# A change to a kernel

A Trainium2 kernel in raw Bass. Each change is traced through the code before it is run; then its result is given, and at the end why.

## The inputs

From the reference program:

~~~python
D_MODEL = 1024
BATCH = 1
SEQ = 1024
DEPTH = 1
DEC_BATCH = 1
DEC_SEQ = 32
PAST_LEN = 2048
CHUNK = 64
N_META = 16
D_LRU = 512
LRU_BLOCKS = 8
LRU_BLOCK = D_LRU // LRU_BLOCKS
CONV_W = 4
LRU_C = 8.0
MLSTM_HEADS = 4
MLSTM_HEAD_DIM = 128
D_MLSTM = MLSTM_HEADS * MLSTM_HEAD_DIM
D_MIX = D_LRU + D_MLSTM
D_IN = 2 * D_LRU + 4 * D_MLSTM + 2 * MLSTM_HEADS
PEER_HEADS = 8
PEER_KEYS = 128
PEER_EXPERTS = PEER_KEYS * PEER_KEYS
PEER_QDIM = 256
PEER_HALF = PEER_QDIM // 2
PEER_TOPK = 16
PEER_BLOCK = 128
EPS = 1e-6
kernel_name = 'hymba_rglru_mlstm_peer_stream_step'
~~~

The reference program's inputs, by name, type and shape:

~~~text
x_prompt: float32 [1, 1024, 1024]
x_sample: float32 [1, 32, 1024]
state_conv: float32 [1, 1, 3, 512]
state_lru: float32 [1, 1, 512]
state_mlstm_c: float32 [1, 1, 4, 128, 128]
state_mlstm_n: float32 [1, 1, 4, 128]
state_mlstm_m: float32 [1, 1, 4]
meta_tokens: float32 [16, 1024]
w_in: float32 [1, 1024, 3080]
b_gates: float32 [1, 8]
conv_w: float32 [1, 4, 512]
conv_b: float32 [1, 512]
lru_wa: float32 [1, 8, 64, 64]
lru_ba: float32 [1, 512]
lru_wx: float32 [1, 8, 64, 64]
lru_bx: float32 [1, 512]
lru_lambda: float32 [1, 512]
mlstm_norm: float32 [1, 512]
w_out: float32 [1, 1024, 1024]
norm_mix: float32 [1, 1024]
norm_ffn: float32 [1, 1024]
peer_wq: float32 [1, 1024, 2048]
peer_keys1: float32 [1, 128, 128]
peer_keys2: float32 [1, 128, 128]
peer_u: float32 [1, 16384, 1024]
peer_v: float32 [1, 16384, 1024]
norm_final: float32 [1024]
~~~

## The kernel

This version passes the check below. Parts that the changes do not touch are left out, as marked.

~~~python
import numpy as np
import concourse.bass as bass
from concourse import mybir
from contextlib import ExitStack
D_MODEL = 1024
SEQ = 1024
SAMPLE = 32
META = 16
D_LRU = 512
HEADS = 4
HEAD = 128
CONV_W = 4
D_IN = 2 * D_LRU + 4 * HEADS * HEAD + 2 * HEADS
PEER_HEADS = 8
TOPK = 16
P = 128
CM = D_MODEL // P
FT = D_LRU // P
BLOCKS = SEQ // P
EPS = 1e-6
GELU_CUBIC = 0.044715
GELU_SCALE = -2.0 * (2.0 / np.pi) ** 0.5
COPIES = P // SAMPLE
RING = 10
SETS = 8
LAG = TOPK + 2
GROUPS = P // SAMPLE
QUERY_SLOTS = 5
VECS = 5 * FT + CM
MASKED = -1.0e30
HEAD_TICKS = TOPK
BLOCK_TICKS = PEER_HEADS * HEAD_TICKS
COPY_LAG = 2
QUERY_TICKS = 7
T_PICK = 10
T_NORM, T_XT, T_XT_OUT = 30, 35, 36
T_RESIDUAL = LAG + GROUPS
PARTS = (0, 2, 4, 5)
WIDE_PARTS = (0, 2, 3, 5)
OUT_PARTS = WIDE_PARTS + tuple(7 + t for t in WIDE_PARTS)
T_XL, T_GATES, T_GL, T_Q, T_K, T_V, T_O = 37, 43, 45, 52, 59, 66, 73
T_CONV = 44
T_ROWS = 46
T_GELU = 51
T_LRU = 55
T_CHUNK = 74
T_OUT = 91
T_NORM2 = 105
T_QUERY0 = 110
T_MIXER = T_NORM
T_SAMPLE_Q = 30
MIXER_PACE = 5
MIXER_LEAD = 3
def spread(ap, axis, n):
    shape = list(ap.shape)
    shape[axis] = n
    return ap.to_broadcast(shape)
def is_count(v, number):
    return isinstance(v, int) and v == number
def program(nc, x_prompt, x_sample, meta, w_in, vecs, conv_w, b_gates, lru_wa, lru_wx, w_out, ffn_row, final_row,
            wq, keys, peer_u, peer_v, conv0, lru0, c0, m0, y_prompt, y_sample, conv_out, lru_out, c_out, m_out):
    fp32, u32 = mybir.dt.float32, mybir.dt.uint32
    ALU, ACT, AX = mybir.AluOpType, mybir.ActivationFunctionType, mybir.AxisListType
    ctx = ExitStack()
    with ctx:
        def sb(name, shape, dt=fp32):
            return ctx.enter_context(nc.sbuf_tensor(name, shape, dt))
        def sem(name):
            return ctx.enter_context(nc.semaphore(name))
# ... lines 70 to 96 left out
        wv = sb("wv", [P, SETS, SAMPLE])
        idxv = sb("idxv", [P, P], u32)
        coefv = sb("coefv", [P, P])
        ef = sb("ef", [P, TOPK])
        takes = sb("takes", [P, GROUPS, P])
        h = sb("h", [P, D_MODEL])
        xn = sb("xn", [P, D_MODEL])
        xT = sb("xT", [P, CM, P])
        xl = sb("xl", [P, FT, CONV_W - 1 + P])
        G = sb("G", [P, FT, P])
# ... lines 107 to 111 left out
        C = sb("C", [P, HEADS, HEAD + 1])
# ... lines 113 to 130 left out
        t2 = xn[:, 512:1024].rearrange("p (f t) -> p f t", f=FT)
        ba, bx, lam, mnorm, convb = (slice(FT * a, FT * a + FT) for a in range(5))
        nmix = slice(5 * FT, 5 * FT + CM)
        wq_buf = [qk, t34]
        q2 = G
# ... lines 136 to 145 left out
        BOTH = SAMPLE + META
        def wq_s(ft):
            return ring[:, ft % QUERY_SLOTS, :].rearrange("p (c t) -> p c t", c=CM)
        acc = ctx.enter_context(nc.psum_tensor("acc", [P, D_MODEL], fp32))
        xcur = ctx.enter_context(nc.psum_tensor("xcur", [P, D_MODEL], fp32))
        bank = [ctx.enter_context(nc.psum_tensor(f"bank{b}", [P, 512], fp32)) for b in range(4)]
        bA, bB, bC, bD = bank
        def by4(b):
            return b[:, :].rearrange("p (f t) -> p f t", f=FT)
        def pair(b):
            return b[:, 0:2 * (HEAD + 1)].rearrange("p (h e) -> p h e", h=2)
# ... lines 157 to 176 left out
        s_wv, s_vsum, s_acc0 = sem("s_wv"), sem("s_vsum"), sem("s_acc0")
        s_idx_ps, s_idxv, s_coef_ps, s_coefv, s_takes = sem("s_idx_ps"), sem("s_idxv"), sem("s_coef_ps"), sem("s_coefv"), sem("s_takes")
        s_acc_out, s_rstd_y, s_y = sem("s_acc_out"), sem("s_rstd_y"), sem("s_y")
        s_xn, s_xt_ps, s_xt = sem("s_xn"), sem("s_xt_ps"), sem("s_xt")
# ... lines 181 to 195 left out
        def streams_before(b):
            return 0 if b is None else b + 1
        def experts_before(b):
            return 0 if b is None else b * P + SAMPLE
        def heads_before(b):
            return 0 if b is None else b * PEER_HEADS + SAMPLE // TOPK
        def n_experts(b):
            return SAMPLE if b is None else P
        def column(b, e):
            return P - SAMPLE + e if b is None else e
        def slots_of(places):
            turns = -(-places // RING)
            short = turns * RING - places
            table, used = [], [0] * RING
            for turn in range(turns):
                cut = (turn + 1) * short // turns - turn * short // turns
                for slot in range(RING - cut):
                    table.append((slot, used[slot]))
                    used[slot] += 1
            return table
        def uses(table, slot):
            return sum(1 for taken, _ in table if taken == slot)
        LEAD = 2 * SAMPLE + LAG
# ... lines 219 to 237 left out
        def group_column(j):
            head, k, g = j // TOPK, j % TOPK // GROUPS, j % GROUPS
            return TOPK * head + GROUPS * g + k
        def spread_bank(tick):
            return bD if 64 <= tick < 72 else bC if 80 <= tick < 104 else bB
        def spread_of(b):
            return b[:, 0:GROUPS * TOPK].rearrange("p (g j) -> p g j", g=GROUPS)
        def query_start(head):
            return T_QUERY0 + QUERY_TICKS * head
        def spread_tick(head):
            return query_start(head) + T_PICK - BLOCK_TICKS
        def rows_count(name):
            return ("xl", "gates", "gl", "q", "k").index(name) + 1
        def projected(v):
            return 1 if is_count(v, 0) or is_count(v, 1) else v
        def tokens_of(v, n):
            return slice(SAMPLE, SAMPLE + n) if is_count(v, 1) else slice(0, n)
        def looped(v):
            return v > 2
# ... lines 257 to 260 left out
            def load_win(g):
                lo, hi = 512 * g, min(512 * g + 512, D_IN)
                sp.dma_start(win[:, :, lo:hi], w_cols[:, :, lo:hi]).then_inc(s_win[g], 16)
            def held():
                sp.sem_inc(s_sp_turn, 1)
            def load_wq(b, tiles):
                for ft in tiles:
                    if ft < 2:
                        sp.wait_ge(s_ym_ps, streams_before(b) + 1)
                    else:
                        sp.wait_ge(s_qp_ps, b * 16 + ft - 1)
                    held()
                    sp.dma_start(wq_buf[ft % 2][:, :, :], wq[ft]).then_inc(s_wq[ft % 2], 16)
            def store_states(stream, v, w):
                sp.wait_ge(s_lru, v + 1)
                sp.dma_start(conv_out[stream], xl[:, :, 0:CONV_W - 1]).then_inc(s_state_out, 16)
                sp.dma_start(lru_out[stream], hst[:, :]).then_inc(s_state_out, 16)
                sp.wait_ge(s_c, v + 1)
                sp.dma_start(c_out[stream], C[:, :, :]).then_inc(s_state_out, 16)
                sp.dma_start(m_out[stream], mst[:, :]).then_inc(s_state_out, 16)
            def store_y(b, dst):
                sp.wait_ge(s_y, streams_before(b) + 1)
                held()
                sp.dma_start(dst, xn[0:n_experts(b), :]).then_inc(s_y_out, 16)
            def load_x(b, block):
                sp.wait_ge(s_xcur, streams_before(b))
                held()
                sp.wait_ge(s_y_out, 16 * b)
                held()
                sp.dma_start(xn[:, :], block).then_inc(s_x, 16)
# ... lines 291 to 332 left out
        def _(pool):
# ... lines 334 to 352 left out
            U, V = 0, 1
            def gathers(order, held):
# ... lines 355 to 357 left out
                for which, b, e in order:
                    if which == U and e % TOPK == 0:
                        pool.wait_ge(s_sel, heads_before(b) + e // TOPK + 1)
                    if which == V and b is not None and e % TOPK == 0:
                        pool.wait_ge(s_idxv, b * PEER_HEADS + e // TOPK + 1)
                    slot, _ = row_of(which, b, e)
                    old = last.get(slot)
# ... lines 365 to 377 left out
            def side_by_side(b, ticks):
                return [x for t in ticks for x in ((U, b, t), (V, b, t - LAG))]
            def over(b):
                last = (None, SAMPLE - LAG) if is_count(b, 0) else (b - 1, P - LAG)
                return [x for t in range(LAG) for x in ((U, b, t), (V, last[0], last[1] + t))]
# ... lines 383 to 390 left out
        def _(pe):
            def mm(out, lhsT, rhs, start=True, stop=True):
                return nc.tensor.matmul(out, lhsT, rhs, start=start, stop=stop)
            def project(out, lo, width, n):
                for c in range(CM):
                    last = mm(out, win[:, c, lo:lo + width], xT[:, c, 0:n], start=c == 0, stop=c == CM - 1)
                return last
            def project_rows(out, lo, width, n):
                for c in range(CM):
                    last = mm(out, xT[:, c, 0:n], win[:, c, lo:lo + width], start=c == 0, stop=c == CM - 1)
                last.then_inc(s_rows_ps, 1)
            def project_part(v, n, b, lo, part, name):
                if n == P:
                    return project(by4(b)[:, part, 0:n], lo + P * part, P, n)
                if part == 0 and v == 0:
                    project_rows(b[0:BOTH, :], lo, 512, BOTH)
                if part == FT - 1:
                    pe.wait_ge(s_rowbuf, rows_count(name))
                    mine = tokens_of(v, n)
                    for f in range(FT):
                        last = nc.tensor.transpose(by4(b)[:, f, 0:n], rowbuf[name][mine, P * f:P * f + P], ident[mine, mine])
                    return last
            def mixer(v, w, n, full, tick, b=None):
# ... lines 414 to 437 left out
                if tick == T_GATES:
                    pe.wait_ge(s_win[6], 16)
                    if b is not None:
                        pe.wait_ge(s_idxv, b * PEER_HEADS + PEER_HEADS)
                        pe.wait_ge(s_coefv, b * PEER_HEADS + 2)
                    if n == P:
# ... lines 444 to 596 left out
            def query(b, head, step):
                half, part = divmod(step, 2)
                if not 0 <= step < 4:
                    return
                ft = 2 * head + half
                if part == 0:
                    if ft == 0:
                        pe.wait_ge(s_x2, streams_before(b) + 1)
                    if ft >= 2:
                        pe.wait_ge(s_q2, b * 16 + ft - 1)
                    pe.wait_ge(s_wq[half], b * 128 + 16 * head + 16)
                    for c in range(CM):
                        last = mm(bank[2 + half][:, 0:P], wq_buf[half][:, c, :], xT[:, c, :], start=c == 0, stop=c == CM - 1)
                    last.then_inc(s_qp_ps, 1)
                else:
                    if half == 0 and head >= 1:
                        pe.wait_ge(s_topk, heads_before(b) + head)
                    pe.wait_ge(s_q2, b * 16 + ft + 1)
                    mm(bA[:, P * half:P * half + P], q2[:, half, :], keysT[:, half, :]).then_inc(s_score, 1)
            def query_sample(tick):
                ft = tick - T_SAMPLE_Q
                if 0 <= ft < 2 * PEER_HEADS:
                    if ft == 0:
                        pe.wait_ge(s_x2, 1)
                    pe.wait_ge(s_wq_s[ft % QUERY_SLOTS], ft // QUERY_SLOTS * 16 + 16)
                    group, at = divmod(ft, 2 * COPIES)
                    q, half = divmod(at, 2)
                    out = acc[SAMPLE * q:SAMPLE * q + SAMPLE, 512 * group + P * half:512 * group + P * half + P]
                    for c in range(CM):
                        last = mm(out, xT_s[:, c, :], wq_s(ft)[:, c, :], start=c == 0, stop=c == CM - 1)
                    last.then_inc(s_qs_tile, 1)
                for group in range(2):
                    if tick == T_SAMPLE_Q + 8 * group + 9:
                        pe.wait_ge(s_qrow, group + 1)
                        for half in range(2):
                            last = nc.tensor.transpose(acc[:, 512 * group + 256 + P * half:512 * group + 256 + P * half + P],
                                                       qrow_s[:, P * half:P * half + P], ident[:, :])
                        last.then_inc(s_qs_ps, 1)
                    if tick == T_SAMPLE_Q + 8 * group + 11:
                        pe.wait_ge(s_q2s, group + 1)
                        for half in range(2):
                            last = mm(acc[:, 512 * group + P * half:512 * group + P * half + P], q2_s[:, half, :], keysT[:, half, :])
                        last.then_inc(s_score_s, 1)
            def take_up(b):
                n = n_experts(b)
                pe.wait_ge(s_h2, streams_before(b) + 1)
                pe.wait_ge(s_topk, 2)
                for half in range(2):
                    last = mm(acc[0:n, 512 * half:512 * half + 512], ident[0:n, 0:n], h[0:n, 512 * half:512 * half + 512], stop=False)
                last.then_inc(s_acc0, 1)
            def add_residual(b, tick):
                g = tick - T_RESIDUAL
                if not 0 <= g < GROUPS:
                    return
                if g == 0:
                    pe.wait_ge(s_h2, streams_before(b) + 1)
                for half in range(2):
                    lo = SAMPLE * ((g + GROUPS // 2 * half) % GROUPS)
                    last = mm(acc[lo:lo + SAMPLE, 512 * half:512 * half + 512], ident[:, SAMPLE * g:SAMPLE * g + SAMPLE],
                              h[:, 512 * half:512 * half + 512], start=False, stop=False)
                if g == GROUPS - 1:
                    last.then_inc(s_acc0, 1)
            def spread_rows(out, values, done):
                for g in range(GROUPS):
                    last = mm(spread_of(out)[:, g, :], takes[:, g, :], values)
                last.then_inc(done, 1)
            def spread_choice(b, head):
                if is_count(b, 0) and head == 0:
                    pe.wait_ge(s_takes, 1)
                pe.wait_ge(s_sel, heads_before(b) + head + 1)
                at = spread_tick(head)
                if at >= 2:
                    copied = b * PEER_HEADS + (at - 2) // TOPK
                else:
                    copied = (b - 1) * PEER_HEADS + (min(at, 0) + BLOCK_TICKS - 2) // TOPK
                if copied > 0:
                    pe.wait_ge(s_coefv, copied)
                spread_rows(bB, ef[:, :], s_idx_ps)
            def spread_coef(b, g, tick, more):
                pe.wait_ge(s_coef, heads_before(b) + g + 1)
                if spread_bank(tick) is bB:
                    at = TOPK * g + TOPK + 1
                    seen = sum(1 for head in range(PEER_HEADS) if spread_tick(head) <= at)
                    if b < BLOCKS - 1:
                        seen += sum(1 for head in range(PEER_HEADS) if spread_tick(head) + BLOCK_TICKS <= at)
                    pe.wait_ge(s_idxv, b * PEER_HEADS + seen)
                if more:
                    if tick == 3 * TOPK + 1:
                        pe.wait_ge(s_mrow, b + 4)
                    if tick == 4 * TOPK + 1:
                        pe.wait_ge(s_q, b + 3)
                    if tick == 5 * TOPK + 1:
                        pe.wait_ge(s_p, b + 3)
                if g or not is_count(b, 0):
                    pe.wait_ge(s_coefv, b * PEER_HEADS + g)
                spread_rows(spread_bank(tick), coef[:, TOPK * g:TOPK * g + TOPK], s_coef_ps)
# ... lines 693 to 706 left out
            def beside(b, tick, more):
                for head in range(PEER_HEADS):
                    query(b, head, tick + BLOCK_TICKS - query_start(head))
                    if tick == spread_tick(head):
                        spread_choice(b, head)
                if tick % TOPK == 1 and tick > TOPK:
                    spread_coef(b, tick // TOPK - 1, tick, more)
                if more:
                    mixer(b + 3, b + 2, P, True, tick, b)
                    for head in range(PEER_HEADS):
                        query(b + 1, head, tick - query_start(head))
                        if tick - BLOCK_TICKS == spread_tick(head):
                            spread_choice(b + 1, head)
# ... lines 720 to 725 left out
            for step in range(LAG + MIXER_LEAD):
                if MIXER_LEAD <= step < SAMPLE - LAG + MIXER_LEAD:
                    expert_sum(None, step - MIXER_LEAD)
                for t in range(T_MIXER + MIXER_PACE * step, T_MIXER + MIXER_PACE * (step + 1)):
                    mixer(2, 1, P, True, t)
                    for head in range(PEER_HEADS):
                        if t < BLOCK_TICKS:
                            query(0, head, t - query_start(head))
                        if t < BLOCK_TICKS and t - BLOCK_TICKS == spread_tick(head):
                            spread_choice(0, head)
            for tick in range(LAG):
                expert_sum(None, SAMPLE - LAG + tick)
                beside(0, tick, False)
            for b in range(BLOCKS - 1):
                for tick in range(LAG, BLOCK_TICKS):
                    expert_sum(b, tick - LAG)
                    add_residual(b, tick)
# ... lines 743 to 748 left out
            b = BLOCKS - 1
            for tick in range(LAG, BLOCK_TICKS):
                expert_sum(b, tick - LAG)
                add_residual(b, tick)
# ... lines 753 to 758 left out
        def _(act):
            count = [0]
            def link(ins):
                count[0] += 1
                ins.then_inc(s_act, 1)
                act.wait_ge(s_act, count[0])
            def restart():
                act.sem_clear(s_act)
                count[0] = 0
            def a(out, in_, func, **kw):
                return nc.scalar.activation(out, in_, func, **kw)
            def rstd(n, col, width):
                link(a(stat[0:n, col + 1:col + 2], stat[0:n, col:col + 1], ACT.Ln, scale=1.0 / width, bias=eps[0:n, :]))
                return a(stat[0:n, col + 2:col + 3], stat[0:n, col + 1:col + 2], ACT.Exp, scale=-0.5)
            def logistic(t, bias):
                link(a(t, t, ACT.Ln, bias=bias))
                return a(t, t, ACT.Exp, scale=-1.0)
            def rows_out(b, width, name):
                act.wait_ge(s_rows_ps, rows_count(name))
                a(rowbuf[name][0:BOTH, :], b[0:BOTH, 0:width], ACT.Copy).then_inc(s_rowbuf, 1)
            def mixer(v, w, n, full, tick):
                m = BOTH if is_count(v, 0) else n
                if is_count(v, 0):
                    if tick == T_XL:
                        rows_out(bA, 512, "xl")
                    if tick == T_GATES:
                        rows_out(bB, 2 * HEADS, "gates")
                    if tick == T_GL:
                        rows_out(bC, 512, "gl")
# ... lines 788 to 791 left out
                if full and tick == T_NORM:
# ... lines 793 to 796 left out
                    link(a(junk, xn[0:m, :], ACT.Square, accum_out=stat[0:m, 0:1]))
                    a(h[0:n, :], xn[0:n, :], ACT.Copy)
                    link(rstd(m, 0, D_MODEL))
                    a(xn[0:m, :], xn[0:m, :], ACT.Copy, scale=stat[0:m, 2:3]).then_inc(s_xn, 1)
                if full and tick == T_XT_OUT:
                    act.wait_ge(s_small, 64)
                    act.wait_ge(s_xt_ps, projected(v))
                    for c in range(CM):
                        last = a(xT[:, c, 0:m], by4(bank[2 + c // 4])[:, c % 4, 0:m], ACT.Copy, scale=vec[:, nmix][:, c:c + 1])
                    last.then_inc(s_xt, 1)
                if tick == T_XL + 5:
# ... lines 808 to 811 left out
                    act.wait_ge(s_xl_ps, v + 1)
                    a(xl[:, :, CONV_W - 1:CONV_W - 1 + n], by4(bA)[:, :, 0:n], ACT.Copy).then_inc(s_xl, 1)
                if tick == T_ROWS - 1:
                    act.wait_ge(s_g_ps, v + 1)
                    if looped(v):
                        act.wait_ge(s_sel, w * PEER_HEADS - 6)
                    act.wait_ge(s_setup, 1)
                    a(rows[0][:, 0:n], bB[0:HEADS, P:P + n], ACT.Identity, scale=-1.0, bias=nbf[:, :]).then_inc(s_fneg, 1)
                if tick == T_ROWS + 1:
                    act.wait_ge(s_fabs, v + 1)
                    link(a(rows[1][:, 0:n], rows[1][:, 0:n], ACT.Exp, scale=-1.0))
                    a(rows[1][:, 0:n], rows[1][:, 0:n], ACT.Ln, bias=1.0).then_inc(s_fln, 1)
                if full and tick == T_GELU:
                    act.wait_ge(s_gl_ps, w + 1)
                    a(G[:, :, 0:n], by4(bC)[:, :, 0:n], ACT.Copy)
                    a(t3[:, :, 0:n], by4(bC)[:, :, 0:n], ACT.Square).then_inc(s_gl, 1)
                if full and tick == T_GELU + 2:
# ... lines 829 to 836 left out
                if full and tick == T_Q + 6:
                    act.wait_ge(s_q_ps, w + 1)
                    a(qT[:, :, 0:n], by4(bD)[:, :, 0:n], ACT.Copy).then_inc(s_q, 1)
                if tick == T_K + 7:
                    act.wait_ge(s_k_ps, v + 1)
                    a(kT[:, :, 0:n], by4(bC)[:, :, 0:n], ACT.Copy, scale=float(HEAD) ** -0.5).then_inc(s_k, 1)
                if tick == T_LRU + 1:
                    act.wait_ge(s_ri_ps, v + 1)
                    for f in range(FT):
                        a(t1[:, f, 0:n], by4(bA)[:, f, 0:n], ACT.Exp, scale=-1.0, bias=neg[:, f:f + 1])
                    for f in range(FT):
                        last = a(t2[:, f, 0:n], by4(bB)[:, f, 0:n], ACT.Exp, scale=-1.0, bias=neg[:, FT + f:FT + f + 1])
                    last.then_inc(s_ri_exp, 1)
                if tick == T_LRU + 3:
# ... lines 851 to 858 left out
                if full and tick == T_V + 6:
                    act.wait_ge(s_v_ps, projected(v))
                    a(vt[0:m, :, 0:HEAD], by4(bB)[0:m, :, :], ACT.Copy).then_inc(s_v, 1)
                if tick == T_LRU + 12:
                    act.wait_ge(s_m2, v + 1)
                    link(a(t1[:, :, 0:n], t1[:, :, 0:n], ACT.Ln))
                    a(t1[:, :, 0:n], t1[:, :, 0:n], ACT.Exp, scale=0.5).then_inc(s_mult, 1)
                if tick == T_V + 5:
                    act.wait_ge(s_cols_ps, v + 1)
                    a(cols[tokens_of(v, n), 0:3, :], bD[tokens_of(v, n), 0:12].rearrange("p (a h) -> p a h", a=3), ACT.Copy)
                    a(cols[:, 4, :], bD[:, 16:20], ACT.Copy).then_inc(s_cols, 1)
                if full and tick == T_CHUNK + 2:
                    act.wait_ge(s_wmask, w + 1)
# ... lines 872 to 887 left out
                if full and tick == T_OUT - 1:
                    act.wait_ge(s_ym_ps, w + 1)
                    for f in range(HEADS):
                        last = a(xc[:, f, 0:n], by4(bC)[:, f, 0:n], ACT.Copy, scale=vec[:, mnorm][:, f:f + 1])
                    last.then_inc(s_ymT, 1)
                if full and tick == T_NORM2 + 1:
# ... lines 894 to 896 left out
                if full and tick == T_NORM2 + 4:
                    act.wait_ge(s_x2_ps, w + 1)
                    to = xT_s if is_count(v, 0) else xT
                    a(to[:, 0:4, 0:n], by4(bC)[:, :, 0:n], ACT.Copy)
                    a(to[:, 4:8, 0:n], by4(bD)[:, :, 0:n], ACT.Copy).then_inc(s_x2, 1)
            def weigh(hh, chosen):
                act.wait_ge(s_gmax, chosen)
                g = gate[:, TOPK * hh:TOPK * hh + TOPK]
                a(g, g, ACT.Exp, bias=gmax[:, hh:hh + 1], accum_out=gsum[:, hh:hh + 1]).then_inc(s_gate, 1)
            def query(b, head, step):
                half = (step - 1) // 2
                if step in (1, 3):
                    ft = 2 * head + half
                    act.wait_ge(s_qp_ps, b * 16 + ft + 1)
                    if ft >= 2:
                        act.wait_ge(s_score, b * 16 + ft - 1)
                    a(q2[:, half, :], bank[2 + half][:, 0:P], ACT.Copy).then_inc(s_q2, 1)
                if step == 8:
                    weigh(head, heads_before(b) + head + 1)
            def query_sample(tick):
                for group in range(2):
                    if tick == T_SAMPLE_Q + 8 * group + 8:
                        act.wait_ge(s_qs_tile, 8 * group + 8)
                        a(qrow_s, acc[:, 512 * group:512 * group + 256], ACT.Copy).then_inc(s_qrow, 1)
                    if tick == T_SAMPLE_Q + 8 * group + 10:
                        act.wait_ge(s_qs_ps, group + 1)
                        a(q2_s[:, :, :], acc[:, 512 * group + 256:512 * group + 512].rearrange("p (f t) -> p f t", f=2),
                          ACT.Copy).then_inc(s_q2s, 1)
                    if tick == T_SAMPLE_Q + 8 * group + 15:
                        weigh(PEER_HEADS - 2 + group, group + 1)
            def take_over(b):
                act.wait_ge(s_xn2, streams_before(b) + 1)
                act.wait_ge(s_x2, streams_before(b) + 1)
                if b is None:
                    for q in range(COPIES):
                        last = a(xcur[SAMPLE * q:SAMPLE * q + SAMPLE, :], xn[0:SAMPLE, :], ACT.Copy)
                else:
                    act.wait_ge(s_dot, experts_before(b))
                    last = a(xcur[:, :], xn[:, :], ACT.Copy)
                last.then_inc(s_xcur, 1)
            def gelu_exp(b, g):
                act.wait_ge(s_arg, heads_before(b) + g + 1)
                act.wait_ge(s_gate, heads_before(b) + g + 1)
                hh = column(b, TOPK * g) // TOPK
                total = gsum[:, hh:hh + 1]
                link(a(gl_a[:, :], gl_a[:, :], ACT.Exp, scale=GELU_SCALE * GELU_CUBIC))
                link(a(gl_a[:, :], gl_a[:, :], ACT.Ln, scale=total, bias=total))
                a(gl_a[:, :], gl_a[:, :], ACT.Exp, scale=-1.0).then_inc(s_gexp, 1)
            def spread_coef(b, g, tick):
                act.wait_ge(s_coef_ps, b * PEER_HEADS + g + 1)
                act.wait_ge(s_wv, experts_before(b))
                for q in range(COPIES):
                    mine = slice(SAMPLE * q, SAMPLE * q + SAMPLE)
                    last = a(coefv[mine, TOPK * g:TOPK * g + TOPK].rearrange("p (g k) -> p g k", g=GROUPS),
                             spread_of(spread_bank(tick))[mine, :, GROUPS * q:GROUPS * q + GROUPS], ACT.Copy)
                last.then_inc(s_coefv, 1)
            def weights(b, j):
                if b is None:
                    if j % TOPK == 0:
                        act.wait_ge(s_coef, heads_before(b) + j // TOPK + 1)
                    at = coef[:, column(b, j):column(b, j) + 1]
                else:
                    if j % TOPK == 0:
                        act.wait_ge(s_coefv, b * PEER_HEADS + j // TOPK + 1)
                    at = coefv[:, group_column(j):group_column(j) + 1]
                if b is not None or j >= SETS:
                    act.wait_ge(s_vsum, experts_before(b) + j - SETS + 1)
                a(wv[:, j % SETS, :], rep[:, :], ACT.Copy, scale=at).then_inc(s_wv, 1)
            def take_sums(b):
                n = n_experts(b)
                act.wait_ge(s_vsum, experts_before(b) + n)
                y = xn[0:n, :]
                if b is None:
                    last = a(y, acc[0:n, :], ACT.Copy)
                else:
                    a(y[:, 0:512], acc[:, 0:512], ACT.Copy)
                    for to, of in ((0, 64), (64, 0)):
                        last = a(y[to:to + 64, 512:1024], acc[of:of + 64, 512:1024], ACT.Copy)
                last.then_inc(s_acc_out, 1)
            def square_sums(b):
                n = n_experts(b)
                y = xn[0:n, :]
                junk = xc[:, :, :].rearrange("p f t -> p (f t)")[0:n, :]
                act.wait_ge(s_acc_out, streams_before(b) + 1)
                link(a(junk, y[:, 0:512], ACT.Square, accum_out=stat[0:n, 8:9]))
                link(a(junk, y[:, 512:1024], ACT.Square, accum_out=stat[0:n, 7:8]))
                link(a(stat[0:n, 6:7], stat[0:n, 7:8], ACT.Identity, bias=stat[0:n, 8:9]))
                rstd(n, 6, D_MODEL).then_inc(s_rstd_y, 1)
            def finish(b, tick):
                done = b - 1 if b else None
                if tick == LAG:
                    restart()
                if tick == LAG + 1:
                    square_sums(done)
            def beside(b, tick, more):
                for head in range(PEER_HEADS):
                    query(b, head, tick + BLOCK_TICKS - query_start(head))
                if tick % TOPK == 1 and tick > TOPK:
                    spread_coef(b, tick // TOPK - 1, tick)
                if more:
                    mixer(b + 3, b + 2, P, True, tick)
                    for head in range(PEER_HEADS):
                        query(b + 1, head, tick - query_start(head))
            nc.scalar.preload_act_table_set("natural_log_exp_and_others")
            act.wait_ge(s_const, 6)
            act.wait_ge(s_setup_a, 1)
            a(sp_t[:, 1, :], sp_t[:, 1, :], ACT.Exp, scale=-1.0).then_inc(s_setup_e, 1)
            act.wait_ge(s_setup_e, 1)
            a(sp_t[:, 2, :], sp_t[:, 1, :], ACT.Ln, bias=1.0).then_inc(s_setup_l, 1)
            for tick in range(T_MIXER, BLOCK_TICKS):
                mixer(0, 0, SAMPLE, True, tick)
            take_over(None)
            for g in range(GROUPS):
                last = a(takes[:, g, :].rearrange("p (q t) -> p q t", q=COPIES),
                         spread(ident[:, SAMPLE * g:SAMPLE * g + SAMPLE].unsqueeze(1), 1, COPIES), ACT.Copy)
            last.then_inc(s_takes, 1)
            for tick in range(T_MIXER, BLOCK_TICKS):
                mixer(1, 1, META, False, tick)
                query_sample(tick)
            for step in range(LAG + MIXER_LEAD):
                if step == MIXER_LEAD:
                    gelu_exp(None, 0)
                if MIXER_LEAD <= step < SAMPLE - LAG + MIXER_LEAD:
                    weights(None, step - MIXER_LEAD)
                for t in range(T_MIXER + MIXER_PACE * step, T_MIXER + MIXER_PACE * (step + 1)):
                    mixer(2, 1, P, True, t)
                    for head in range(PEER_HEADS):
                        if t < BLOCK_TICKS:
                            query(0, head, t - query_start(head))
            take_over(0)
            gelu_exp(None, 1)
            for tick in range(LAG):
                weights(None, SAMPLE - LAG + tick)
                if tick == LAG - 1:
                    take_sums(None)
                if tick == TOPK:
                    gelu_exp(0, 0)
                beside(0, tick, False)
            for b in range(BLOCKS - 1):
                for tick in range(LAG, BLOCK_TICKS):
                    if tick % TOPK == 0:
                        gelu_exp(b, tick // TOPK - 1)
                    weights(b, tick - LAG)
                    finish(b, tick)
                    beside(b, tick, True)
                take_over(b + 1)
                for tick in range(LAG):
                    if tick == 0:
                        gelu_exp(b, PEER_HEADS - 1)
                    if tick == TOPK:
                        gelu_exp(b + 1, 0)
# ... lines 1048 to 1053 left out
            b = BLOCKS - 1
            for tick in range(LAG, BLOCK_TICKS):
                if tick % TOPK == 0:
                    gelu_exp(b, tick // TOPK - 1)
# ... lines 1058 to 1069 left out
        def _(dve):
            count = [0]
            def link(ins):
                count[0] += 1
                ins.then_inc(s_dve, 1)
                dve.wait_ge(s_dve, count[0])
                return ins
            def held():
                dve.sem_inc(s_dve_turn, 1)
            def restart():
                dve.sem_clear(s_dve)
                count[0] = 0
            tt, ts, stt = dve.tensor_tensor, dve.tensor_scalar, dve.scalar_tensor_tensor
            def setup():
                dve.wait_ge(s_small, 64)
                link(ts(sp_t[:, 0, :], vec[:, lam], -1.0, None, ALU.mult))
                stt(sp_t[:, 1, :], sp_t[:, 0, :], -1.0, sp_t[:, 0, :], ALU.mult, ALU.max).then_inc(s_setup_a, 1)
                ts(neg[:, :], vec[:, 0:2 * FT], -1.0, None, ALU.mult)
                ts(nbf[:, :], bg[:, 1:2], -1.0, None, ALU.mult)
                dve.wait_ge(s_setup_l, 1)
                e, ln, z, z2, p = (sp_t[:, k, :] for k in (1, 2, 3, 4, 5))
                link(ts(z, e, 2.0, None, ALU.add))
                link(dve.reciprocal(z, z))
                link(tt(z, z, e, ALU.mult))
                link(tt(z2, z, z, ALU.mult))
                link(ts(p, z2, 1.0 / 7, 1.0 / 5, ALU.mult, ALU.add))
                link(tt(p, p, z2, ALU.mult))
                link(ts(p, p, 1.0 / 3, None, ALU.add))
                link(tt(p, p, z2, ALU.mult))
                link(ts(p, p, 1.0, 2.0, ALU.add, ALU.mult))
                link(tt(p, p, z, ALU.mult))
                link(ts(z2.bitcast(u32), e, 0.2, None, ALU.is_lt))
                link(dve.copy_predicated(ln, z2.bitcast(u32), p))
                link(stt(ln, sp_t[:, 0, :], 0.0, ln, ALU.max, ALU.add))
                ts(decay_c[:, 0:FT], ln, -8.0, None, ALU.mult)
                ts(decay_c[:, FT:2 * FT], ln, 16.0, None, ALU.mult).then_inc(s_setup, 1)
            def top16(values, work, out_v, out_i):
                link(dve.max(out_v[:, 0:8], values))
                link(dve.match_replace(work, out_v[:, 0:8], values, -3.0e38))
                link(dve.max(out_v[:, 8:16], work))
                dve.max_index(out_i[:, 0:8], out_v[:, 0:8], values)
                return link(dve.max_index(out_i[:, 8:16], out_v[:, 8:16], work))
            def choose(scores, temp, hh, chosen, step):
                less, sums = temp[:, 0:TOPK * TOPK], temp[:, TOPK * TOPK:2 * TOPK * TOPK]
                square = [P, 2, TOPK, TOPK]
                hits = temp.rearrange("p (w k j) -> p w k j", w=2, k=TOPK)
                mine = slice(TOPK * hh, TOPK * hh + TOPK)
                if step == 0:
                    top16(scores[0], less[:, 0:P], tops[:, 0, :], topi[:, 0, :])
                if step == 1:
                    top16(scores[1], less[:, P:2 * P], tops[:, 1, :], topi[:, 1, :])
                    tt(sums.rearrange("p (a b) -> p a b", a=TOPK), spread(tops[:, 0, :].unsqueeze(2), 2, TOPK),
                       spread(tops[:, 1, :].unsqueeze(1), 1, TOPK), ALU.add).then_inc(s_topk, 1)
                best, among = gate[:, mine], ci[:, 0, :]
                if step == 2:
                    dve.wait_ge(s_topk, chosen)
                    held()
                    link(dve.max(best[:, 0:8], sums))
                    link(dve.match_replace(less, best[:, 0:8], sums, -3.0e38))
                    link(dve.max(best[:, 8:16], less))
                if step == 3:
                    dve.max_index(among[:, 0:8], best[:, 0:8], sums)
                    link(dve.max_index(among[:, 8:16], best[:, 8:16], less))
                    ts(gmax[:, hh:hh + 1], best[:, 0:1], -1.0, None, ALU.mult).then_inc(s_gmax, 1)
                    ts(ci[:, 1, :], among, 4, None, ALU.logical_shift_right)
                    link(ts(ci[:, 2, :], among, TOPK - 1, None, ALU.bitwise_and))
                if step == 4:
                    link(tt(hits, ci[:, 1:3, :].unsqueeze(3).to_broadcast(square),
                            iota[:, :].unsqueeze(1).unsqueeze(1).to_broadcast(square), ALU.is_equal))
                    link(tt(hits, hits, topi[:, :, :].unsqueeze(2).to_broadcast(square), ALU.mult))
                if step == 5:
                    link(dve.tensor_reduce(eh[:, :, :], hits, AX.X, ALU.add))
                    link(stt(ef[:, :], eh[:, 0, :], float(P), eh[:, 1, :], ALU.mult, ALU.add))
                    dve.tensor_copy(idx[:, mine], ef[:, :]).then_inc(s_sel, 1)
            def query(b, head, step):
                step -= 4
                if not 0 <= step < 6:
                    return
                if step == 0:
                    dve.wait_ge(s_score, b * 16 + 2 * head + 2)
                    held()
                if step == 5:
                    if head >= PEER_HEADS - SAMPLE // TOPK:
                        dve.wait_ge(s_vsum, SAMPLE)
                pair_of = [bA[:, P * half:P * half + P] for half in range(2)]
                choose(pair_of, choice, head, heads_before(b) + head + 1, step)
            def spread_choice(b, head):
                dve.wait_ge(s_idx_ps, b * PEER_HEADS + head + 1)
                for q in range(COPIES):
                    mine = slice(SAMPLE * q, SAMPLE * q + SAMPLE)
                    last = dve.tensor_copy(idxv[mine, TOPK * head:TOPK * head + TOPK].rearrange("p (g k) -> p g k", g=GROUPS),
                                           spread_of(bB)[mine, :, GROUPS * q:GROUPS * q + GROUPS])
                last.then_inc(s_idxv, 1)
            def query_sample(tick):
                for group in range(2):
                    step = tick - (T_SAMPLE_Q + 8 * group + 12)
                    if 0 <= step < 6:
                        if step == 0:
                            dve.wait_ge(s_score_s, group + 1)
                        pair_of = [acc[:, 512 * group + P * half:512 * group + P * half + P] for half in range(2)]
                        choose(pair_of, choice_s, PEER_HEADS - 2 + group, group + 1, step)
            def mixer(v, w, n, full, tick):
                if tick in (T_CONV, T_CONV + 1):
                    if tick == T_CONV:
                        dve.wait_ge(s_xl, v + 1)
                    for j in range(CONV_W // 2):
                        j += CONV_W // 2 * (tick - T_CONV)
                        for f in range(FT):
                            src = xl[:, f, j:j + n]
                            if j == 0:
                                last = ts(xc[:, f, 0:n], src, cw[:, f, 0:1], vec[:, convb][:, f:f + 1], ALU.mult, ALU.add)
                            else:
                                last = stt(xc[:, f, 0:n], src, cw[:, f, j:j + 1], xc[:, f, 0:n], ALU.mult, ALU.add)
                        if j < CONV_W - 1:
# ... lines 1184 to 1192 left out
                if tick == T_ROWS + 2:
                    dve.wait_ge(s_fln, v + 1)
                    link(stt(rows[1][:, 0:n], rows[0][:, 0:n], 0.0, rows[1][:, 0:n], ALU.max, ALU.add))
                    link(dve.tensor_tensor_scan(rows[2][:, 0:n], ones4[:, 0:n], rows[1][:, 0:n], 0.0, ALU.mult, ALU.subtract))
                    link(stt(rows[3][:, 0:n], bB[0:HEADS, 0:n], bg[:, 0:1], rows[2][:, 0:n], ALU.add, ALU.subtract))
                    link(dve.tensor_tensor_scan(rows[4][:, 0:n], rows[3][:, 0:n], rows[3][:, 0:n], mst[:, :], ALU.max, ALU.max))
                    ts(rows[5][:, 0:n], rows[4][:, 0:n], -1.0, None, ALU.mult)
# ... lines 1200 to 1248 left out
                if tick == T_V + 7:
                    dve.wait_ge(s_kt_ps, v + 1)
                    dve.wait_ge(s_cols, v + 1)
                    mine = tokens_of(v, n)
                    tt(kw[mine, :, :], by4(bC)[mine, :, :], spread(cols[mine, 2, :].unsqueeze(2), 2, HEAD), ALU.mult).then_inc(s_kw, 1)
                if full and tick == T_CHUNK + 1:
                    dve.wait_ge(s_bc_ps, w + 1)
                    tt(t3[0:n, :, 0:n], by4(bA)[0:n, :, 0:n], spread(mask[0:n, 0:n].unsqueeze(1), 1, HEADS), ALU.add).then_inc(s_wmask, 1)
                    dve.wait_ge(s_q, w + 1)
                    tt(t2[:, :, 0:n], by4(bB)[:, :, 0:n], qT[:, :, 0:n], ALU.mult).then_inc(s_qd, 1)
                if full and tick == T_CHUNK + 5:
                    dve.wait_ge(s_w, w + 1)
# ... lines 1261 to 1307 left out
            def dot(b, e):
                slot, arrived = row_of(0, b, e)
                if e == 0:
                    dve.wait_ge(s_xcur, streams_before(b) + 1)
                dve.wait_ge(s_row[slot], arrived)
                row = ring[:, slot, :]
                stt(row, row, 1.0, xcur[:, :], ALU.mult, ALU.mult, accum_out=dots[:, column(b, e):column(b, e) + 1]).then_inc(s_dot, 1)
            def gelu_arg(b, g):
                first = column(b, TOPK * g)
                d = dots[:, first:first + TOPK]
                dve.wait_ge(s_dot, experts_before(b) + TOPK * g + TOPK)
                link(tt(gl_a[:, :], d, d, ALU.mult))
                link(stt(gl_a[:, :], gl_a[:, :], 1.0 / GELU_CUBIC, d, ALU.add, ALU.mult))
                ts(gl_a[:, :], gl_a[:, :], -25.5 / GELU_CUBIC, None, ALU.max).then_inc(s_arg, 1)
                dve.wait_ge(s_gate, heads_before(b) + g + 1)
                link(tt(gl_b[:, :], d, gate[:, first:first + TOPK], ALU.mult))
            def coefficients(b, g):
                dve.wait_ge(s_gexp, heads_before(b) + g + 1)
                tt(coef[:, column(b, TOPK * g):column(b, TOPK * g) + TOPK], gl_a[:, :], gl_b[:, :], ALU.mult).then_inc(s_coef, 1)
            def dots_of(b, e):
                dot(b, e)
                if e % TOPK == TOPK - 1:
                    gelu_arg(b, e // TOPK)
            def finish(b):
                n = n_experts(b)
                dve.wait_ge(s_rstd_y, streams_before(b) + 1)
                y = xn[0:n, :]
                stt(y, y, stat[0:n, 8:9], final_bc[0:n, :], ALU.mult, ALU.mult).then_inc(s_y, 1)
            def beside(b, tick, more):
                for head in range(PEER_HEADS):
                    query(b, head, tick + BLOCK_TICKS - query_start(head))
                    if tick == spread_tick(head) + COPY_LAG:
                        spread_choice(b, head)
                if more:
                    mixer(b + 3, b + 2, P, True, tick)
                    for head in range(PEER_HEADS):
                        query(b + 1, head, tick - query_start(head))
                        if tick - BLOCK_TICKS == spread_tick(head) + COPY_LAG:
                            spread_choice(b + 1, head)
            dve.wait_ge(s_const, 6)
            setup()
            for tick in range(T_MIXER, BLOCK_TICKS):
                mixer(0, 0, SAMPLE, True, tick)
            dve.wait_ge(s_state_out, 64)
            dve.memset(xl[:, :, 0:CONV_W - 1], 0.0)
            dve.memset(hst[:, :], 0.0)
            dve.memset(C[:, :, :], 0.0)
            dve.memset(mst[:, :], 0.0).then_inc(s_reset, 1)
            dve.wait_ge(s_reset, 1)
            for tick in range(T_MIXER, BLOCK_TICKS):
                mixer(1, 1, META, False, tick)
                query_sample(tick)
            for e in range(LAG):
                dots_of(None, e)
            for step in range(LAG + MIXER_LEAD):
                if step == MIXER_LEAD:
                    coefficients(None, 0)
                if MIXER_LEAD <= step < SAMPLE - LAG + MIXER_LEAD:
                    dots_of(None, LAG + step - MIXER_LEAD)
                for t in range(T_MIXER + MIXER_PACE * step, T_MIXER + MIXER_PACE * (step + 1)):
                    mixer(2, 1, P, True, t)
                    for head in range(PEER_HEADS):
                        if t < BLOCK_TICKS:
                            query(0, head, t - query_start(head))
                        if t < BLOCK_TICKS and t - BLOCK_TICKS == spread_tick(head) + COPY_LAG:
                            spread_choice(0, head)
            for tick in range(LAG):
                dots_of(0, tick)
                if tick == TOPK:
                    coefficients(0, 0)
                if tick == 0:
                    coefficients(None, 1)
                beside(0, tick, False)
            for b in range(BLOCKS - 1):
                restart()
                for tick in range(LAG, BLOCK_TICKS):
                    if tick == LAG + 3:
                        finish(b - 1 if b else None)
                    dots_of(b, tick)
                    if tick % TOPK == 0:
                        coefficients(b, tick // TOPK - 1)
                    beside(b, tick, True)
                for tick in range(LAG):
                    if tick == 0:
                        coefficients(b, PEER_HEADS - 1)
                    dots_of(b + 1, tick)
                    if tick == TOPK:
# ... lines 1395 to 1397 left out
            b = BLOCKS - 1
            for tick in range(LAG, BLOCK_TICKS):
                if tick == LAG + 3:
                    finish(b - 1)
# ... lines 1402 to 1407 left out
def kernel(**inputs):
# ... lines 1409 to 1411 left out
    def channels(x):
        x = x.reshape(x.shape[0], -1, P)
        return np.ascontiguousarray(x.transpose(2, 1, 0))
    def halves(x):
        return np.ascontiguousarray(x.reshape(FT, 2, 64, 64).transpose(1, 2, 0, 3))
# ... lines 1417 to 1450 left out
    aps = [nc.dram_tensor(k, v.shape, fp32, kind="ExternalInput").ap() for k, v in ins.items()]
    aps += [nc.dram_tensor(k, s, fp32, kind="ExternalOutput").ap() for k, s in outs.items()]
    program(nc, *aps)
    r = run_bass_kernel_spmd(nc, [ins], core_ids=[0]).results[0]
    def states(s):
        return (r["conv_out"][s].transpose(2, 1, 0).reshape(1, 1, CONV_W - 1, D_LRU),
                r["lru_out"][s].T.reshape(1, 1, D_LRU),
                r["c_out"][s][:, :, 0:HEAD].transpose(1, 0, 2)[None, None],
                r["c_out"][s][:, :, HEAD].T[None, None],
                r["m_out"][s].reshape(1, 1, HEADS))
# ... lines 1461 to 1463 left out
~~~

## The check

Each version is built for the chip and then run in the instruction-level simulator with its race detector on. The run must end, and the outputs must be finite and agree with the reference within bounds. A version can fail by a data race, a semaphore race, a deadlock, NaN or inf, wrong values, a read of memory that it has not written, or a refusal by the build. The simulator fills memory that was never written with NaN and refuses most reads of bytes that still belong to an earlier tile. The race detector takes semaphore waits and drains, with what follows from them, as order. Queue order serves between TensorE's matmuls and transposes, except in the row-tile case below; on another engine it does not order a compute instruction's write after an earlier compute instruction's read, whatever the distance. It also counts as data races, when nothing orders them, two engines on one PSUM bank and 32-partition quadrant, reads included; two matmuls from different row tiles of one tiling mode into one bank and quadrant; and two Pool instructions in which different Q7 cores both read or both write the same 16 partitions, the cores being counted from each operand's start partition. A wait on an engine's compute instruction covers its earlier compute instructions. Most reads of SBUF or PSUM bytes last written under another tensor's name are refused, padding included.

## Change 1, to the kernel above

~~~diff
--- before.py
+++ after.py
@@ -23,7 +23,7 @@
 COPIES = P // SAMPLE
 RING = 10
 SETS = 8
-LAG = TOPK + 2
+LAG = TOPK + 4
 GROUPS = P // SAMPLE
 QUERY_SLOTS = 5
 VECS = 5 * FT + CM
~~~

### Trace

1. The diff has one hunk: `LAG = TOPK + 2` becomes `LAG = TOPK + 4`, so LAG goes from 18 to 20. Derived names move with it:
   - `T_RESIDUAL = LAG + GROUPS` goes 22 to 24, and `LEAD = 2 * SAMPLE + LAG` goes 82 to 84.
   - `SAMPLE - LAG` goes 14 to 12, and `P - LAG` goes 110 to 108.
   - The bounds of every `range(LAG)`, `range(LAG, BLOCK_TICKS)` and `range(LAG + MIXER_LEAD)` loop move.
   - Touched, among others: ring slots, `acc`, `wv`, `coefv`, `xn`, and semaphores s_wv, s_vsum, s_coefv, s_acc0, s_acc_out, s_act. No shape changes.

2. Do the sample's loops still cover each expert once? On the vector engine `range(LAG)` gives dots 0..19. Then steps 3..14 give `LAG + step - MIXER_LEAD` = 20..31, which is complete. On the scalar engine steps 3..14 give weights 0..11, then `SAMPLE - LAG + tick` gives 12..31 over ticks 0..19. `over(0)` starts V at (None, 12), which agrees. Coverage closes.

3. Does the longer step loop damage the mixer? It spans t from 30 up to 30 + 5·23 − 1 = 144, where it formerly ended at 134. Printed mixer ticks stop near 109, and queries are guarded by `t < BLOCK_TICKS`. Nothing printed acts in the additional ticks.

4. Does the residual still precede the reuse of `h`? `add_residual` now runs at ticks 24..27, after expert sums 0..3 at ticks 20..23. The scalar engine rewrites `h` at T_NORM = 30. The tick order is intact; the waits of lines 793 to 796 are left out.

5. Does `finish` still fit ahead of tick 30? `restart` falls at tick 20, `square_sums` at 21, and the vector `finish` at LAG + 3 = 23. Every `link` waits for its own increment, so the clear at tick 20 meets no outstanding wait in `link`. This fits.

6. Ring slots: `slots_of(84)` would give 9 turns with 6 places short, and `slots_of(82)` 9 turns with 8 short; both are well formed. `row_of` and part of `gathers` are left out, so slot assignment is not judged.

7. Next come fixed ticks that LAG does not move. `beside` on the scalar engine calls `spread_coef(b, tick // TOPK - 1, tick)` when `tick % TOPK == 1 and tick > TOPK`, so its first call is at tick 17 with g = 0. That function contains `act.wait_ge(s_wv, experts_before(b))`, guarding the rewrite of `coefv` after earlier reads. Question: are that many weights issued by tick 17?

8. For b = 0, `experts_before(0)` is 0·128 + 32 = 32. The printed incrementer of s_wv is `a(wv[:, j % SETS, :], ...).then_inc(s_wv, 1)` in `weights`, on this same scalar queue.
   - Formerly, steps 3..16 gave 14 weights, and ticks 0..17 gave j = 14..31. At tick 17 `weights(None, 31)` preceded `beside(0, 17, False)`, so the count could reach exactly 32.
   - Now steps give 12 weights, and ticks 0..17 give j = 12..29, making 30. Weights 30 and 31 belong to ticks 18 and 19, behind the wait in the same queue.

9. Can something else raise s_wv to 32? No other printed line increments it, and the engine cannot pass the wait to reach `weights(None, 30)`. The wait for 32 is stuck at 30. All calls in this first loop, `weights`, `take_sums`, `gelu_exp` and `beside`, are printed, so the order is certain.

10. Does an earlier wait in the same call change this? `act.wait_ge(s_coef_ps, 1)` precedes it. It needs the tensor engine's `spread_coef` at tick 17, which needs s_coef ≥ heads_before(0) + 1 = 3, supplied by vector `coefficients(0, 0)` at tick 16. Whether it is met or not, the scalar engine cannot get through to weight 30.

11. Consequences: the tensor engine's `expert_sum(None, 30)` depends on weight 30, s_vsum cannot reach 32, and `take_sums(None)` at tick 19 is never issued. Later blocks would have the same shortage: at tick 17 weights reach only P − LAG + 17 = 125 of 127.

12. Weighing: steps 2 to 5 close on the printed lines and step 6 rests on unseen lines. Steps 7 to 9 give a scalar queue waiting on its own later instructions, on every schedule, before block 0's expert sums begin. No other fault is established ahead of it. The forecast is a deadlock at the s_wv wait in `spread_coef(0, 0, 17)`.

Verdict before the run: it deadlocks (chance of passing: 2 in 100).

### Result

The version deadlocked.

~~~text
DeadlockException: Deadlock detected!
simulate(): machine quiescent with 20 timeline(s) still parked — deadlock:
  Core 0: ACT waits for an instruction of its own.
  Core 0: ACT is stuck at I-21150 (Activation, kernel.py:769): s_wv (Sem145) is 30 and must be >= 32. ACT I-21155 (Activation, kernel.py:769) would add 1, but comes 4 instructions after this wait, on the same engine; 1025 more instructions would add to it.
  Core 0: PL is stuck at I-1049 (EventSemaphore, just before kernel.py:375): s_vsum (Sem146) is 30 and must be >= 31. PE 
~~~

## Trying a fix

Steps 7 to 9 found this: ACT's wait in `spread_coef(0, 0, 17)` sees s_wv at 30 and needs 32. The repair must order only the rewrite of coefv after its last readers, the previous block's same-head weights; block 0 has none, since sample weights read `coef`.

~~~diff
--- before.py
+++ after.py
@@ -945,5 +945,6 @@
             def spread_coef(b, g, tick):
                 act.wait_ge(s_coef_ps, b * PEER_HEADS + g + 1)
-                act.wait_ge(s_wv, experts_before(b))
+                if b > 0:
+                    act.wait_ge(s_wv, experts_before(b - 1) + TOPK * g + TOPK)
                 for q in range(COPIES):
                     mine = slice(SAMPLE * q, SAMPLE * q + SAMPLE)
~~~

At tick 17 of a later block 126 weights of the previous block are issued and only 16 are needed; later heads come after all 128. `group_column` keeps head g inside the 16 columns rewritten, so the read-before-write order stays. Block 0 needs no wait. The risk is an order that the stronger wait gave elsewhere, or an unseen fixed tick or ring slot that assumes a lag of 18. Printed waits on s_vsum and s_acc_out still close, so passing is likelier than not. Chance of passing: 77 in 100.

The patched version passed the check.

The run confirms that LAG of 20 runs to the end in the simulator, with the narrower wait leaving no race that the detector reports; the patched version was not run on a chip. The patch cures the cycle and keeps the whole change. It gives up only the order that ACT's wait took from the previous block's weights beyond the same head, for every head but the last, and in block 0 from the sample's weights, none of which reads `coefv`. The figure of 126 weights rests on the left-out loop tail and is likely. No other printed place needs mending.

## Why change 1 failed

The deciding rule comes from the code's counts: an engine's wait can be met only by increments issued ahead of it, or by another engine. At LAG 18 the counts are 14 + 18, and weight 31 precedes the wait within tick 17, with nothing to spare. The Trainium skill's PSUM page calls the ScalarE queue strict FIFO, so a chip would hang too; not run.

The trace in hindsight. Steps 7 to 9 decided it, and they hold. In step 11 the claim about later blocks, 108 + 17 = 125, needs the scalar engine's left-out loop tail, so it is likely; the same step's dependence of `expert_sum(None, 30)` on weight 30 rested on a left-out body, and the stall of s_vsum agrees with it. Step 4's waits and step 6's slot assignment also lay in left-out lines; the patched version passed with both at the new lag, so neither hid a second fault that the check finds.

To carry over. When a lag constant shifts one loop but other calls stay at fixed ticks, recount every same-engine wait at those ticks against the increments issued before it, especially where the passing count meets the wait exactly.
